# Reordered start-up loads and an activation-table preload in the projection phase; the causal mask of the fox probabilities moved from a PSUM add to a GpSimd select on the exponentials

A Trainium2 kernel in raw Bass, reviewed for correctness before it was run.

## The reference

~~~python
import math
import jax, jax.numpy as jnp
from jax import lax
import numpy as np
D_MODEL = 1024
BATCH = 1
SEQ = 2048
DEPTH = 1
DEC_BATCH = 8
DEC_SEQ = 16
PAST_LEN = 1024
CHUNK = 64
Q_BLOCK = 128
HD = 64
FOX_HEADS = 8
FOX_WIDTH = FOX_HEADS * HD
DIFF_HEADS = 4
DIFF_WIDTH = DIFF_HEADS * 2 * HD
N_BUCKETS = 32
MAX_DISTANCE = 128
NORM_EPS = 1e-6
SCALE = HD ** -0.5
NEG_INF = -1e30
_SIZES = (FOX_WIDTH, FOX_WIDTH, FOX_WIDTH, FOX_WIDTH, FOX_HEADS,
          DIFF_WIDTH, DIFF_WIDTH, DIFF_WIDTH, DIFF_WIDTH, D_MODEL, D_MODEL)
IN_WIDTH = sum(_SIZES)
SPLIT_POINTS = tuple(sum(_SIZES[:i + 1]) for i in range(len(_SIZES) - 1))
kernel_name = "fox_diffattn_gated_hybrid_stream_step"
def rmsnorm(x, g):
    xf = x.astype(jnp.float32)
    y = xf * lax.rsqrt(jnp.mean(xf * xf, axis=-1, keepdims=True) + NORM_EPS) * g.astype(jnp.float32)
    return y.astype(x.dtype)
def t5_bucket(rel):
    nb = N_BUCKETS // 2
    side = jnp.where(rel > 0, nb, 0)
    n = jnp.abs(rel)
    max_exact = nb // 2
    large = max_exact + (jnp.log(jnp.maximum(n, 1).astype(jnp.float32) / max_exact)
                         / math.log(MAX_DISTANCE / max_exact) * (nb - max_exact)).astype(jnp.int32)
    large = jnp.minimum(large, nb - 1)
    return side + jnp.where(n < max_exact, n, large)
def sweep_queries(fn, qpos, *q_args):
    T = qpos.shape[0]
    if T <= Q_BLOCK or T % Q_BLOCK != 0:
        return fn(qpos, *q_args)
    nb = T // Q_BLOCK
    blk = lambda a: jnp.moveaxis(a.reshape(a.shape[0], nb, Q_BLOCK, *a.shape[2:]), 1, 0)
    out = lax.map(lambda args: fn(*args), (qpos.reshape(nb, Q_BLOCK),) + tuple(blk(a) for a in q_args))
    out = jnp.moveaxis(out, 0, 1)
    return out.reshape(out.shape[0], T, *out.shape[3:])
def _layer(x, past_fk, past_fv, past_fl, past_dk, past_dv, norm_g, w_in, b_f,
           lq1, lk1, lq2, lk2, subln_g, w_up_f, w_up_d, w_o, rel_bias, lambda_init):
    B, T, _ = x.shape
    P = past_fk.shape[1]
    dt = x.dtype
    f32 = jnp.float32
    h = rmsnorm(x, norm_g)
    proj = h @ w_in
    fq, fk, fv, fz, fl, dq, dk, dv, dz, ga, gb = jnp.split(proj, SPLIT_POINTS, axis=-1)
    fq = fq.reshape(B, T, FOX_HEADS, HD)
    fk = fk.reshape(B, T, FOX_HEADS, HD)
    fv = fv.reshape(B, T, FOX_HEADS, HD)
    logf = jax.nn.log_sigmoid((fl + b_f).astype(f32))
    dq = dq.reshape(B, T, DIFF_HEADS, 2, HD)
    dk = dk.reshape(B, T, DIFF_HEADS, 2, HD)
    dv = dv.reshape(B, T, DIFF_HEADS, 2 * HD)
    qpos = P + jnp.arange(T, dtype=jnp.int32)
    kpos = jnp.arange(P + T, dtype=jnp.int32)
    kf = jnp.concatenate([past_fk, fk], axis=1).astype(f32)
    vf = jnp.concatenate([past_fv, fv], axis=1).astype(f32)
    cum = lax.cumsum(jnp.concatenate([past_fl.astype(f32), logf], axis=1), axis=1)
    ck = jnp.swapaxes(cum, 1, 2)
    cq = cum[:, P:]
    def fox_block(qp, q, c):
        s = jnp.einsum('bqhd,bkhd->bhqk', q.astype(f32), kf) * SCALE
        s = s + jnp.swapaxes(c, 1, 2)[..., :, None] - ck[:, :, None, :]
        s = jnp.where(kpos[None, :] <= qp[:, None], s, NEG_INF)
        p = jax.nn.softmax(s, axis=-1)
        return jnp.einsum('bhqk,bkhd->bqhd', p, vf)
    of = sweep_queries(fox_block, qpos, fq, cq)
    kd = jnp.concatenate([past_dk, dk], axis=1).astype(f32)
    vd = jnp.concatenate([past_dv, dv], axis=1).astype(f32)
    lam = (jnp.exp(jnp.sum(lq1.astype(f32) * lk1.astype(f32)))
           - jnp.exp(jnp.sum(lq2.astype(f32) * lk2.astype(f32))) + lambda_init)
    table = rel_bias.astype(f32)
    def diff_block(qp, q):
        s = jnp.einsum('bqhmd,bkhmd->bhmqk', q.astype(f32), kd) * SCALE
        bias = table[t5_bucket(kpos[None, :] - qp[:, None])]
        s = s + jnp.transpose(bias, (2, 0, 1))[None, :, None]
        mask = (kpos[None, :] // CHUNK) <= (qp[:, None] // CHUNK)
        s = jnp.where(mask, s, NEG_INF)
        p = jax.nn.softmax(s, axis=-1)
        a = p[:, :, 0] - lam * p[:, :, 1]
        return jnp.einsum('bhqk,bkhe->bqhe', a, vd)
    od = sweep_queries(diff_block, qpos, dq)
    od = rmsnorm(od, subln_g) * (1.0 - lambda_init)
    yf = of.reshape(B, T, FOX_WIDTH).astype(dt) * jax.nn.silu(fz)
    yd = od.reshape(B, T, DIFF_WIDTH).astype(dt) * jax.nn.silu(dz)
    merged = jax.nn.sigmoid(ga) * (yf @ w_up_f) + jax.nn.sigmoid(gb) * (yd @ w_up_d)
    out = x + merged @ w_o
    return out, (fk, fv, logf.astype(dt), dk, dv)
def setup_inputs(seed: int = 0) -> dict:
    key = jax.random.key(seed)
    ks = jax.random.split(key, 24)
    nrm = lambda k, shape, s=1.0: jax.random.normal(k, shape, jnp.float32) * s
    return {
        "x_prompt": nrm(ks[0], (BATCH, SEQ, D_MODEL)),
        "x_sample": nrm(ks[1], (DEC_BATCH, DEC_SEQ, D_MODEL)),
        "cache_fox_k": nrm(ks[2], (DEPTH, DEC_BATCH, PAST_LEN, FOX_HEADS, HD)),
        "cache_fox_v": nrm(ks[3], (DEPTH, DEC_BATCH, PAST_LEN, FOX_HEADS, HD)),
        "cache_fox_logf": jax.nn.log_sigmoid(3.0 + nrm(ks[4], (DEPTH, DEC_BATCH, PAST_LEN, FOX_HEADS))),
        "cache_diff_k": nrm(ks[5], (DEPTH, DEC_BATCH, PAST_LEN, DIFF_HEADS, 2, HD)),
        "cache_diff_v": nrm(ks[6], (DEPTH, DEC_BATCH, PAST_LEN, DIFF_HEADS, 2 * HD)),
        "norm_in_g": 1.0 + nrm(ks[7], (DEPTH, D_MODEL), 0.05),
        "w_in": nrm(ks[8], (DEPTH, D_MODEL, IN_WIDTH), D_MODEL ** -0.5),
        "b_forget": 3.0 + nrm(ks[9], (DEPTH, FOX_HEADS), 0.5),
        "lambda_q1": nrm(ks[10], (DEPTH, HD), 0.1),
        "lambda_k1": nrm(ks[11], (DEPTH, HD), 0.1),
        "lambda_q2": nrm(ks[12], (DEPTH, HD), 0.1),
        "lambda_k2": nrm(ks[13], (DEPTH, HD), 0.1),
        "subln_g": 1.0 + nrm(ks[14], (DEPTH, 2 * HD), 0.05),
        "w_up_fox": nrm(ks[15], (DEPTH, FOX_WIDTH, D_MODEL), FOX_WIDTH ** -0.5),
        "w_up_diff": nrm(ks[16], (DEPTH, DIFF_WIDTH, D_MODEL), DIFF_WIDTH ** -0.5),
        "w_o": nrm(ks[17], (DEPTH, D_MODEL, D_MODEL), D_MODEL ** -0.5),
        "rel_bias": nrm(ks[18], (N_BUCKETS, DIFF_HEADS), 0.5),
        "final_norm_g": 1.0 + nrm(ks[19], (D_MODEL,), 0.05),
    }
def reference(x_prompt, x_sample, cache_fox_k, cache_fox_v, cache_fox_logf, cache_diff_k, cache_diff_v,
              norm_in_g, w_in, b_forget, lambda_q1, lambda_k1, lambda_q2, lambda_k2, subln_g,
              w_up_fox, w_up_diff, w_o, rel_bias, final_norm_g):
    hp, hs = x_prompt, x_sample
    Bp = x_prompt.shape[0]
    dt = x_prompt.dtype
    new_p, new_s = [], []
    for l in range(DEPTH):
        lambda_init = 0.8 - 0.6 * math.exp(-0.3 * l)
        w = (norm_in_g[l], w_in[l], b_forget[l], lambda_q1[l], lambda_k1[l], lambda_q2[l], lambda_k2[l],
             subln_g[l], w_up_fox[l], w_up_diff[l], w_o[l], rel_bias, lambda_init)
        hp, st_p = _layer(hp,
                          jnp.zeros((Bp, 0, FOX_HEADS, HD), dt), jnp.zeros((Bp, 0, FOX_HEADS, HD), dt),
                          jnp.zeros((Bp, 0, FOX_HEADS), dt),
                          jnp.zeros((Bp, 0, DIFF_HEADS, 2, HD), dt), jnp.zeros((Bp, 0, DIFF_HEADS, 2 * HD), dt),
                          *w)
        hs, st_s = _layer(hs, cache_fox_k[l], cache_fox_v[l], cache_fox_logf[l], cache_diff_k[l], cache_diff_v[l], *w)
        new_p.append(st_p)
        new_s.append(st_s)
    y_prompt = rmsnorm(hp, final_norm_g)
    y_sample = rmsnorm(hs, final_norm_g)
    stk = lambda states, i: jnp.stack([s[i] for s in states], axis=0)
    fox_k_p, fox_v_p, fox_logf_p, diff_k_p, diff_v_p = (stk(new_p, 0), stk(new_p, 1), stk(new_p, 2), stk(new_p, 3), stk(new_p, 4))
    fox_k_s, fox_v_s, fox_logf_s, diff_k_s, diff_v_s = (stk(new_s, 0), stk(new_s, 1), stk(new_s, 2), stk(new_s, 3), stk(new_s, 4))
    return (y_prompt, y_sample, fox_k_p, fox_v_p, fox_logf_p, diff_k_p, diff_v_p,
            fox_k_s, fox_v_s, fox_logf_s, diff_k_s, diff_v_s)
_drawn_inputs = setup_inputs
def setup_inputs(seed=0):
    import zlib
    import numpy as np
    out = dict(_drawn_inputs(seed))
    spreads = {}
    factors = {'cache_fox_logf': 4.818, 'lambda_q1': 8.0, 'lambda_q2': 3.144, 'subln_g': 4.587}
    for name, (base, spread) in spreads.items():
        noise = np.random.default_rng([zlib.crc32(name.encode()), seed]).standard_normal(out[name].shape)
        drawn = base * np.exp(spread * noise) if base else spread * noise
        out[name] = __import__('jax').numpy.asarray(drawn.astype(out[name].dtype))
    for name, factor in factors.items():
        out[name] = (out[name] * factor).astype(out[name].dtype)
    return out
~~~

## The kernel before

This version passed the check below.

Parts that the change does not touch are left out, as marked.

~~~python
import collections
import itertools
import math
from contextlib import ExitStack
import numpy as np
import concourse.bass as bass
from concourse import mybir
F32 = mybir.dt.float32
F32R = mybir.dt.float32r
BF16 = mybir.dt.bfloat16
ALU = mybir.AluOpType
ACT = mybir.ActivationFunctionType
AX = mybir.AxisListType
D_MODEL, SEQ, DEC_BATCH, DEC_SEQ, PAST = 1024, 2048, 8, 16, 1024
HD, FOX_HEADS, DIFF_HEADS = 64, 8, 4
WIDTH = 512
N_BUCKETS, MAX_DISTANCE = 32, 128
EPS = 1e-6
NEG = -1e30
LAMBDA_INIT = 0.8 - 0.6 * math.exp(-0.3 * 0)
P = 128
TOKENS = SEQ + DEC_BATCH * DEC_SEQ
TILES = TOKENS // P
PROMPT_TILES = SEQ // P
DK = D_MODEL // P
COL = dict(fq=0, fk=512, fv=1024, fz=1536, fl=2048, dq=2056, dk=2568, dv=3080, dz=3592, ga=4104, gb=5128)
# ... lines 27 to 30 left out
class Scope:
    def __init__(self, nc, ctx, prefix, keep):
        self.nc, self.ctx, self.prefix, self.keep = nc, ctx, prefix, keep
    def sb(self, name, shape, dt=F32):
        return self.ctx.enter_context(self.nc.sbuf_tensor(self.prefix + name, shape, dt))
    def ps(self, name, shape, dt=F32):
        return self.ctx.enter_context(self.nc.psum_tensor(self.prefix + name, shape, dt))
    def sem(self, name):
        sem = self.nc.alloc_semaphore(name=self.prefix + name)
        self.keep.append(sem)
        return sem
PASSES = [[(0, 512), (512, 512)], [(0, 384), (384, 384), (768, 384)]]
PASS_COLS = [1024, 1152]
PASS_PROMPT = [7, 9]
PAIRS = [(0, 4), (1, 5, 2, 6, 3, 7)]
def qkv(kinds, fts):
    return [(kind, COL[("d" if ft >= 4 else "f") + kind] + ft % 4 * P, ft) for ft in fts for kind in kinds]
COLUMNS = [("f", COL["fl"], 0)] + qkv("qkv", PAIRS[0])
# ... lines 49 to 51 left out
NT = len(COLUMNS)
NG = 2 * NT
def project(nc, d, keep, link):
    s = Scope(nc, None, "p_", keep)
    KT, KEYS, SEQS = KEY_TILES_S, PAST + DEC_SEQ, 4
# ... lines 57 to 88 left out
    with ExitStack() as space:
# ... lines 90 to 104 left out
        with ExitStack() as first:
            t_ = Scope(nc, first, "t_", keep)
            BH = DEC_BATCH * FOX_HEADS
# ... lines 108 to 113 left out
            rbw = t_.sb("rbw", [N_BUCKETS, DIFF_HEADS, P])
            hot = t_.sb("hot", [N_BUCKETS, 2, REL])
            wide = t_.sb("wide", [P, 2, DIFF_HEADS, REL])
            band = t_.sb("band", [P, 2, DIFF_HEADS, BAND])
# ... lines 118 to 124 left out
    yield
    const_in, eps_set = s.sem("const_in"), s.sem("eps_set")
    x_in = [s.sem(f"x_in{i}") for i in range(3)]
    squared, rooted, inverted, scaled = (s.sem(n) for n in ("squared", "rooted", "inverted", "scaled"))
# ... lines 129 to 136 left out
    f_act, f_dve, lf_out, lf_stored = s.sem("f_act"), s.sem("f_dve"), s.sem("lf_out"), s.sem("lf_stored")
    past_in, past_turned, line_made, new_in, nckS_stored = (s.sem(n) for n in (
        "past_in", "past_turned", "line_made", "new_in", "nckS_stored"))
    bucket_in, rbw_made, wide_ready, wide_taken, wide_out, band_in, band_step, band_stored = (s.sem(n) for n in (
        "bucket_in", "rbw_made", "wide_ready", "wide_taken", "wide_out", "band_in", "band_step", "band_stored"))
    lfT_in, cum_step, nck_stored = s.sem("lfT_in"), s.sem("cum_step"), s.sem("nck_stored")
    k_in = [s.sem(f"k_in{b}") for b in range(SEQS)]
    small_in, v_in, sel_in, set_made = s.sem("small_in"), s.sem("v_in"), s.sem("sel_in"), s.sem("set_made")
    scored, added, maxed, weighed = (s.sem(n) for n in ("scored", "added", "maxed", "weighed"))
    v_inverted, v_summed, rows_made, merged, o_made, o_stored = (s.sem(n) for n in (
        "v_inverted", "v_summed", "rows_made", "merged", "o_made", "o_stored"))
    finished = s.sem("finished")
    kind_of = lambda g: COLUMNS[g % NT][0]
    pass_of = lambda g: g // NT
    chunks = lambda g: PASSES[pass_of(g)]
    tiles_of = lambda p: PASS_COLS[p] // P
    evictor = lambda g: "act" if kind_of(g) in "qzg" else "dve"
    groups = lambda g: [(t0, min(4, tiles_of(pass_of(g)) - t0)) for t0 in range(0, tiles_of(pass_of(g)), 4)]
    def events():
        out = [("X", 0), ("LW", 0), ("X", 1), ("X", 2), ("LW", 1), ("N", 0), ("W", 0), ("N", 1)]
        def head(t):
            return [("H", t, 0), ("H", t, 1)]
        for t in range(4):
            if t + 3 < 8:
                out.append(("X", t + 3))
            out += [("N", t + 2)] if t + 2 < 8 else []
            out += head(t)
            if t == 1:
                out.append(("W", 1))
        out += [("M", 0, 0), ("X", 7), ("N", 6)] + head(4) + [("V", 0, 0), ("M", 1, 0), ("N", 7)] + head(5) + [("V", 1, 0)]
        out += head(6) + head(7) + [("M", 0, 1), ("V", 0, 1), ("LW", 2), ("M", 1, 1), ("V", 1, 1), ("W", 2), ("LW", 3), ("R", 1), ("S", 1)]
        side = collections.defaultdict(list)
        def at(g, c, *items):
            side[g, c].extend(items)
        at(2, 0, ("F", 0, 0), ("B0",))
        for i in range(8):
            at(2 + i // 2, i % 2, ("B1", i))
        at(2, 1, ("F", 0, 1))
        at(3, 0, ("F", 0, 2))
        at(4, 0, ("F", 0, 3))
# ... lines 177 to 191 left out
        at(NT + 10, 0, ("C3",))
        slot = lambda n: (NT + n // 3, n % 3)
        for n in range(UNITS):
            s0 = FIRST_SLOT + STRIDE * n
# ... lines 196 to 228 left out
    UNITS, FIRST_SLOT, STRIDE = 16, 4, 7
    EVENTS = events()
# ... lines 231 to 258 left out
    for g in rows_at:
        rows_before[g] = max([rows_at[o] for o in rows_at if o < g] + [0])
    last_chunk = lambda g: (g, len(chunks(g)) - 1)
    OP = 1152
    PASS0 = max(acc_at[a] for a in acc_at if a[0] < NT) + 1
    S_SMALL, S_V = 16 * 11, 16 * 5
# ... lines 265 to 271 left out
    def x_rows(t):
        if t == 7:
            return d["x_sample"].rearrange("b t m -> (b t) m")
        tile = t if t < 7 else t - 1
        return d["x_prompt"][0, tile * P:(tile + 1) * P, :]
    def h_cols(t):
        p = t // 8 if t < 8 else 1
        at = t if p == 0 else t - 8
        return p, slice(at * P, (at + 1) * P)
    def prompt_cols(p):
        return slice(0, 7 * P) if p == 0 else slice(7 * P, SEQ)
    def sync(sp):
        sp.dma_start(ident[:], d["ident"]).then_inc(const_in, 16)
        sp.dma_start(bias, d["b_forget"].rearrange("a h -> h a")).then_inc(const_in, 16)
        for ev_ in EVENTS:
            what = ev_[0]
            if what == "X":
                t = ev_[1]
                if t >= 3:
                    sp.wait_ge(scaled, t - 2)
                sp.dma_start(x[:, t % 3, :], x_rows(t)).then_inc(x_in[t % 3], 16)
                if t == 0:
                    sp.dma_start(gain[:], d["norm_in_g"].to_broadcast([P, D_MODEL])).then_inc(const_in, 16)
            elif what == "LW":
                g = ev_[1]
                if g >= 2:
                    sp.wait_ge(lo_made, g - 1)
                col = COLUMNS[g % NT][1]
                sp.dma_start(raw[:, g % 2], d["w_in"][0, :, col:col + P].rearrange("(k p) n -> p k n", p=P)).then_inc(w_in_[g % 2], 16)
                if g == 1:
                    sp.dma_start(rb[:], d["rel_bias"]).then_inc(bucket_in, 16)
                    sp.dma_start(hot[:], d["buckets"]).then_inc(bucket_in, 16)
                    for b in range(DEC_BATCH):
                        sp.dma_start(past[:, :, b, :], d["cache_fox_logf"][0, b].rearrange("(t p) h -> p t h", p=P)).then_inc(past_in, 16)
            elif what == "S":
                g = ev_[1]
                kind, p, ft = kind_of(g), pass_of(g), COLUMNS[g % NT][2]
                n_p = PASS_PROMPT[p] * P
                if kind in "zg":
                    sp.wait_ge(taken["act"], taken_at[last_chunk(g)])
                    dst = d[kind + "T"]
                    sp.dma_start(dst[ft, :, prompt_cols(p)], ev[:, g % 2, 0:n_p]).then_inc(stored[g % 2], 16)
                    if p == 0:
                        sp.dma_start(dst[ft, :, SEQ:TOKENS], ev[:, g % 2, n_p:n_p + P]).then_inc(stored[g % 2], 16)
                elif kind in "qk":
                    sp.wait_ge(taken[evictor(g)], taken_at[last_chunk(g)])
# ... lines 318 to 461 left out
    def evict(eng, g, c):
# ... lines 463 to 480 left out
        elif kind == "f":
            last = nc.vector.tensor_scalar(fl[pass_of(g)][:, at:at + n], src[0:FOX_HEADS], bias, None, ALU.add)
        else:
            last = nc.vector.tensor_copy(dst, src)
        last.then_inc(taken[evictor(g)], 1)
    def gpsimd(pool):
        for ev_ in EVENTS:
            if ev_[0] == "R":
# ... lines 489 to 493 left out
                    pool.wait_ge(split_stored, 32 * (n - 1))
                src = ev[:, g % 2, 0:n_p]
                nc.gpsimd.tensor_scalar(ev_hi[:, 0:n_p], src, 1.0, 1.0, ALU.mult, ALU.mult).then_inc(split_hi_made, 1)
                pool.wait_ge(split_hi_made, n)
                nc.gpsimd.tensor_tensor(ev_lo[:, 0:n_p], src, ev_hi[:, 0:n_p].bitcast(F32), ALU.subtract).then_inc(split_lo_made, 1)
                pool.wait_ge(split_lo_made, n)
            elif ev_[0] == "ATT":
                if ev_[1] == ("I", 0):
                    quiet(pool)
                link["attention"]["gpsimd"](pool, [ev_[1]])
        pool.wait_ge(finished, 1)
    def scalar(act):
        act.wait_ge(eps_set, 2)
        for ev_ in EVENTS:
            what = ev_[0]
            if what == "W":
                g = ev_[1]
                act.wait_ge(w_in_[g % 2], 16 * (g // 2 + 1))
                if g >= 2:
                    act.wait_ge(summed, acc_at[last_chunk(g - 2)] + 1)
                nc.scalar.copy(w_hi[g % 2][:], raw[:, g % 2]).then_inc(hi_made, 1)
            elif what == "N":
                t = ev_[1]
                act.wait_ge(x_in[t % 3], 16 * (t // 3 + 1))
                if t >= 2:
# ... lines 519 to 521 left out
                act.wait_ge(squared, t + 1)
                nc.scalar.activation(root[:, t:t + 1], ms[:, t:t + 1], ACT.Sqrt, bias=eps).then_inc(rooted, 1)
            elif what == "H":
                t, half = ev_[1:]
# ... lines 526 to 556 left out
            elif what == "Q":
                n = ev_[1]
                act.wait_ge(maxed, n + 1)
                if n:
                    act.wait_ge(turned, turn_at["E", n - 1, 2] + 1)
                    act.wait_ge(v_inverted, n)
                nc.scalar.activation(e_s[:], tab[:, 0:KEYS], ACT.Exp, bias=s_stat[:, 0:1], accum_out=s_stat[:, 1:2]).then_inc(weighed, 1)
            elif what == "C1":
                act.wait_ge(past_turned, 2)
                nc.scalar.copy(line[:, 0:PAST], tab[0:BH, 0:PAST]).then_inc(line_made, 1)
    def vector(dve):
        nc.vector.memset(eps, EPS).then_inc(eps_set, 1)
        nc.vector.memset(one, 1.0).then_inc(eps_set, 1)
        dve.wait_ge(const_in, 48)
        for ev_ in EVENTS:
            what = ev_[0]
# ... lines 573 to 628 left out
            elif what == "B0":
                dve.wait_ge(bucket_in, 32)
                nc.vector.tensor_copy(rbw[:], rb[:].rearrange("b (h a) -> b h a", a=1)
                                      .to_broadcast([N_BUCKETS, DIFF_HEADS, P])).then_inc(rbw_made, 1)
# ... lines 633 to 636 left out
            elif what == "C1":
                dve.wait_ge(line_made, 1)
                dve.wait_ge(new_in, 16 * DEC_BATCH)
                nc.vector.tensor_copy(cumS[:, 0:1], line[:, 0:1]).then_inc(line_made, 1)
                dve.wait_ge(line_made, 2)
                nc.vector.tensor_tensor_scan(cumS[:], one[0:BH].to_broadcast([BH, PAST + DEC_SEQ]), line[:], 0.0,
                                             ALU.mult, ALU.subtract).then_inc(line_made, 2)
            elif what == "B3":
                i = ev_[1]
                if i == 0:
                    dve.wait_ge(band_in, 16 * 2 * DIFF_HEADS)
                    nc.vector.memset(band[0:HD, 0, :, BAND - HD:BAND], NEG)
                    nc.vector.memset(band[HD:P, 1, :, 0:HD], NEG).then_inc(band_step, 1)
                    dve.wait_ge(band_step, 1)
                    nc.vector.tensor_copy(part[0][:], band[:]).then_inc(band_step, 1)
# ... lines 652 to 689 left out
            elif what == "Q":
# ... lines 691 to 693 left out
                if not diff:
                    tail = add[:, PAST:KEYS]
                    nc.vector.tensor_tensor(tail, tail, causal, ALU.add).then_inc(added, 1)
                    dve.wait_ge(added, 2 * n + 1)
                dve.wait_ge(scored, n + 1)
# ... lines 699 to 736 left out
    def tensor(pe):
        pe.wait_ge(const_in, 48)
        def turn_slot(ev_):
            n = turn_at[ev_]
# ... lines 741 to 743 left out
        for ev_ in EVENTS:
# ... lines 745 to 847 left out
            elif what == "B1":
# ... lines 849 to 851 left out
                else:
                    pe.wait_ge(wide_taken, i)
                nc.tensor.matmul(tab[:, 1024:1024 + REL], rbw[:, i % 4, :], hot[:, i // 4, :], start=True, stop=True).then_inc(wide_ready, 1)
            elif what == "C0":
                half = ev_[1]
                pe.wait_ge(past_in, 16 * DEC_BATCH)
                for t in range(4 * half, 4 * half + 4):
                    last = nc.tensor.transpose(tab[0:BH, t * P:(t + 1) * P], past[:, t, :, :].rearrange("p b h -> p (b h)"), ident[:])
# ... lines 860 to 863 left out
MERGE_N = 384
MERGE_EVEN = 5
MERGE_LAST = TOKENS - MERGE_EVEN * MERGE_N
N_DIFF = 4
STAGED = 8
def merge(nc, d, keep, link):
    s = Scope(nc, None, "e_", keep)
    N = MERGE_N
    HALF = D_MODEL // 2
# ... lines 873 to 880 left out
    with ExitStack() as space:
# ... lines 882 to 899 left out
        U = [[s.ps(f"U{i}{j}", [P, 512]) for j in range(2)] for i in range(2)]
# ... lines 901 to 917 left out
    CH = MERGE_EVEN + 1
# ... lines 919 to 921 left out
    ROWS = [(c, tt) for c in range(CH) for tt in range(rows_of(c))]
    row_at = {r: n for n, r in enumerate(ROWS)}
    WEIGHTS = [(h, k) for h in range(2) for k in range(DK)]
    NW = len(WEIGHTS)
    NH = NW // 2
# ... lines 927 to 1006 left out
    EARLY = early()
    EVENTS = events()
    Y_KIND = [("d", 0), ("d", 1), ("f", 0), ("f", 1), ("d", 2), ("f", 2), ("d", 3), ("f", 3)]
# ... lines 1010 to 1031 left out
    def sync(sp, events):
        att = link["attention"]
        for ev_ in events:
            what = ev_[0]
            if what == "I":
                sp.dma_start(gcol, d["subln_g"].rearrange("a p -> p a")).then_inc(const_in, 16)
                att["pair_done"](sp)
            elif what == "LW":
# ... lines 1040 to 1070 left out
            elif what == "LG":
# ... lines 1072 to 1076 left out
                for side in range(2):
                    sp.dma_start(pair[:, dt % 2, side, 0:width(c)], d["gT"][side * DK + dt, :, tokens(c)]).then_inc(pair_in[dt % 2], 16)
    def gpsimd(pool, events):
        for ev_ in events:
            if ev_[0] == "I":
                nc.gpsimd.memset(eps, EPS).then_inc(const_set, 1)
                nc.gpsimd.memset(ones[:], 1.0 / P).then_inc(const_set, 1)
                pool.dma_start(gain[:], d["final_norm_g"].rearrange("(a n) -> a n", a=1).to_broadcast([P, D_MODEL])).then_inc(gain_in, 16)
            elif ev_[0] == "W":
                n = ev_[1]
                if n < NH:
                    pool.wait_ge(raw_in[n % STAGED], 16)
                    nc.gpsimd.tensor_scalar(up_part(up_hi, n), staged(n), 1.0, 1.0, ALU.mult, ALU.mult).then_inc(up_hi_pool, 1)
                    pool.wait_ge(up_hi_pool, n + 1)
                else:
# ... lines 1092 to 1110 left out
    def scalar(act, events):
        for ev_ in events:
# ... lines 1113 to 1133 left out
            elif what == "MN":
# ... lines 1135 to 1137 left out
                act.wait_ge(mean_made, g + 1)
                nc.scalar.activation(bank, bank, ACT.Ln, bias=eps).then_inc(logged, 1)
                act.wait_ge(logged, g + 1)
                nc.scalar.activation(bank, bank, ACT.Exp, scale=-0.5).then_inc(rooted, 1)
# ... lines 1142 to 1169 left out
    def vector(dve, events):
        for ev_ in events:
            what = ev_[0]
            if what == "SQ" and ev_[1:] == (0, 0):
                dve.wait_ge(const_in, 16)
                nc.vector.tensor_scalar(gcol, gcol, 1.0 - LAMBDA_INIT, None, ALU.mult).then_inc(gcol_set, 1)
                dve.wait_ge(gcol_set, 1)
# ... lines 1177 to 1306 left out
KEY_TILES_S = PAST // P
BAND = 2 * P
REL = 3 * P
# ... lines 1310 to 1321 left out
QUERIES = 4 * P
BLOCKS = SEQ // QUERIES
CHUNK_KEYS = 1024
def prompt_attention(nc, d, keep, link):
    s = Scope(nc, None, "a_", keep)
    MAPS = 2
    FT = 8
    pair_of = lambda f: f // 2 + 4 * (f % 2)
    ROW_C = HD + 2
    E_SLOTS, W_SLOTS = 6, 3
    with ExitStack() as space:
        s.ctx = space
        maps = [[[s.sb(f"{n}_0{m}", [P, SEQ], F32R) for m in range(MAPS)] for n in ("q1", "k1", "q2", "k2")]]
    yield
    with ExitStack() as space:
        s.ctx = space
        with ExitStack() as small:
            s.ctx = small
            with ExitStack() as early:
                lam_prod = Scope(nc, early, "a_", keep).sb("lam_prod", [P, 2, HD])
            nmax, total = s.sb("nmax", [P, 2, 2, 8]), s.sb("total", [P, 2, 2, 8])
            nm, gap, log_sum, const = (s.sb(n, [P, 2, 8]) for n in ("nm", "gap", "log_sum", "const"))
            scaled_sum = s.sb("scaled_sum", [P, 2, 8])
            c_hi, c_lo = s.sb("c_hi", [8, P], F32R), s.sb("c_lo", [8, P], F32R)
            ident, ident16 = s.sb("ident", [P, P]), s.sb("ident16", [P, P], BF16)
            lam_in, lam = s.sb("lam_in", [P, 4, HD]), s.sb("lam", [P, 8])
            causal = s.sb("causal", [P, 2, P], BF16)
            v = [s.sb("v0", [P, PROMPT_TILES, P])]
            link["v0"] = v[0]
        s.ctx = space
        s.sb("space", [P, 6 * D_MODEL])
        maps.append([[s.sb(f"{n}_1{m}", [P, SEQ], F32R) for m in range(MAPS)] for n in ("q1", "k1", "q2", "k2")])
        q1, k1, q2, k2 = ([maps[f][n] for f in range(2)] for n in range(4))
        e = s.sb("e", [P, E_SLOTS, MAPS, QUERIES])
        w = s.sb("w", [P, W_SLOTS, QUERIES])
        o = s.sb("o", [P, 2, QUERIES])
        v.append(s.sb("v1", [P, PROMPT_TILES, P]))
        band = s.sb("band", [P, 2, 3, BAND], BF16)
        sa = [s.ps(f"sa{i}", [P, CHUNK_KEYS]) for i in range(2)]
        cT = s.ps("cT", [P, 512])
        op = s.ps("op", [P, QUERIES])
        sb_ = [s.ps(f"sb{m}", [P, QUERIES]) for m in range(MAPS)]
    yield
    maps_in = [[s.sem(f"maps_in{f}{m}") for m in range(MAPS)] for f in range(2)]
    side_in, v_in = ([s.sem(f"{n}{f}") for f in range(2)] for n in ("side_in", "v_in"))
    const_in, const_set = s.sem("const_in"), s.sem("const_set")
    ones_set, causal_set = [s.sem(f"ones_set{f}") for f in range(2)], s.sem("causal_set")
    a_scored, a_maxed, a_summed = s.sem("a_scored"), s.sem("a_maxed"), s.sem("a_summed")
    f_dve, f_act, c_turned = s.sem("f_dve"), s.sem("f_act"), s.sem("c_turned")
    c_in = [s.sem(f"c_in{i}") for i in range(2)]
    b_scored, e_made, w_made, multiplied = (s.sem(n) for n in ("b_scored", "e_made", "w_made", "multiplied"))
    o_made = s.sem("o_made")
    stored = [s.sem(f"stored{i}") for i in range(2)]
    NB = FT * BLOCKS
    A_UNITS = []
    B_UNITS = []
    for b in range(NB):
        Q = b % BLOCKS
        for t in range(4):
            for m in range(MAPS):
                for c in range(1 + Q // 2):
                    A_UNITS.append((b, m, t, c))
        B_UNITS += [(b, kt) for kt in range(4 * Q + 4)]
    NA, NU = len(A_UNITS), len(B_UNITS)
    NUF = NU // FT
    is_diff = lambda b: b // BLOCKS % 2 == 1
    n_diff = list(itertools.accumulate([0] + [is_diff(b) for b, kt in B_UNITS]))
    a_width = lambda a: min(CHUNK_KEYS, (4 * (a[0] % BLOCKS) + a[2] + 1) * P - CHUNK_KEYS * a[3])
    a_first = {b: min(i for i, a in enumerate(A_UNITS) if a[0] == b) for b in range(NB)}
    a_last = {b: max(i for i, a in enumerate(A_UNITS) if a[0] == b) for b in range(NB)}
    b_first = {b: min(i for i, u in enumerate(B_UNITS) if u[0] == b) for b in range(NB)}
    b_last = {b: max(i for i, u in enumerate(B_UNITS) if u[0] == b) for b in range(NB)}
    two = lambda b: b % BLOCKS >= 2
    dve_at, act_at = {}, {}
    for b in range(NB):
        for step in (["min", "gap", "scale", "add"] if two(b) else []) + ["const", "hi", "lo"]:
            dve_at[b, step] = len(dve_at) + 1
        for step in (["exp"] if two(b) else []) + ["ln"]:
            act_at[b, step] = len(act_at) + 1
    def side_total(f):
        return 16 * (6 if f % 2 else 2) * (f // 2 + 1)
    LEAD = 9
    STEP = 300
    a_work = list(itertools.accumulate([0] + [a_width(unit) + STEP for unit in A_UNITS]))
    RATE = 1.04 * a_work[NA] / NU
    FINISH = ["X", 0, 1, 2, None, None, 3, 4]
    def events():
        head = [[] for _ in range(HEAD_FIRST + HEAD_SLOTS)]
        head[0] += [("I", 0)]
        for n in range(6 * MAPS):
            head[1 + n] += [("LM", 0, n // 6, n % 6)]
        head[4] += [("LS", 0)]
        head[6 * MAPS - 1] += [("I", 2)]
        head[6 * MAPS + 1] += [("LV", 0)]
        head[HEAD_FIRST] += [("I", 3)]
        out, finish = [], []
# ... lines 1418 to 1481 left out
    HEAD_FIRST, HEAD_SLOTS = 15, 12
    HEAD, EVENTS = events()
    def valid(u):
        b, kt = B_UNITS[u]
        return slice(max(0, kt - 4 * (b % BLOCKS)) * P, QUERIES)
# ... lines 1487 to 1495 left out
    def sync(sp, events):
        def load_side(f):
# ... lines 1498 to 1502 left out
            else:
                if f == 0:
                    sp.wait_ge(ones_set[0], 4)
                for m in range(MAPS):
                    sp.dma_start(k2[z][m][HD:HD + 2, :].bitcast(F32), d["nck"][f + m]).then_inc(side_in[z], 16)
# ... lines 1508 to 1520 left out
        def load(f):
            load_side(f)
            for m in range(MAPS):
                for n in range(6):
                    load_map(f, m, n)
            load_v(f)
        for ev in events:
            if ev == ("I", 0):
                sp.dma_start(ident[:], d["ident"]).then_inc(const_in, 16)
                for n, name in enumerate(("lambda_q1", "lambda_k1", "lambda_q2", "lambda_k2")):
                    sp.dma_start(lam_in[:, n, :], d[name].to_broadcast([P, HD])).then_inc(const_in, 16)
            elif ev[0] == "MERGE":
                link["merge"]["sync"](sp, [ev[1]])
# ... lines 1534 to 1545 left out
            elif ev[0] == "O":
                b = ev[1]
                f, Q = b // BLOCKS, b % BLOCKS
                sp.wait_ge(o_made, b + 1)
                sp.dma_start(d["oT"][pair_of(f), :, Q * QUERIES:(Q + 1) * QUERIES], o[:, b % 2, :]).then_inc(stored[b % 2], 16)
    def gpsimd(pool, events):
        for ev in events:
            if ev == ("I", 0):
                for m in range(MAPS):
                    nc.gpsimd.memset(k2[0][m][HD:HD + 4, :].bitcast(F32), 1.0).then_inc(ones_set[0], 1)
                    nc.gpsimd.memset(q2[0][m][HD:HD + 4, :].bitcast(F32), 1.0).then_inc(ones_set[0], 1)
                pool.wait_ge(ones_set[0], 4)
                nc.gpsimd.memset(causal[:], 0.0).then_inc(causal_set, 1)
                pool.wait_ge(causal_set, 1)
                nc.gpsimd.affine_select(out=causal[:, 0], in_=causal[:, 0], compare_op=ALU.is_ge, fill=NEG, base=0,
                                        pattern=[[-1, P]], channel_multiplier=1).then_inc(causal_set, 1)
                nc.gpsimd.affine_select(out=causal[:, 1], in_=causal[:, 1], compare_op=ALU.is_ge, fill=NEG, base=0,
                                        pattern=[[1, P]], channel_multiplier=-1).then_inc(causal_set, 1)
            elif ev == ("I", 1):
                for m in range(MAPS):
                    nc.gpsimd.memset(k2[1][m][HD:HD + 4, :].bitcast(F32), 1.0).then_inc(ones_set[1], 1)
                    nc.gpsimd.memset(q2[1][m][HD:HD + 4, :].bitcast(F32), 1.0).then_inc(ones_set[1], 1)
                pool.wait_ge(ones_set[1], 4)
                for m in range(MAPS):
                    nc.gpsimd.memset(k2[1][m][HD:HD + 2, :].bitcast(F32), 0.0).then_inc(ones_set[1], 1)
            elif ev[0] == "MERGE":
                link["merge"]["gpsimd"](pool, [ev[1]])
            elif ev[0] == "F" and ev[2] == 4:
                b = ev[1]
                f, Q = b // BLOCKS, b % BLOCKS
                pool.wait_ge(f_dve, dve_at[b, "lo"])
                for m in range(MAPS):
                    for r, part in enumerate((c_hi, c_lo)):
                        pool.dma_start(q2[f % 2][m][ROW_C + r:ROW_C + r + 1, Q * QUERIES:(Q + 1) * QUERIES].bitcast(F32),
                                     part[4 * m:4 * m + 4, :].bitcast(F32)).then_inc(c_in[b % 2], 16)
    def scalar(act, events):
        for ev in events:
            if ev == ("I", 1):
                nc.scalar.preload_act_table_set("natural_log_exp_and_others")
            elif ev[0] == "MERGE":
                link["merge"]["scalar"](act, [ev[1]])
            elif ev == ("I", 2):
                act.wait_ge(const_in, 16 * 5)
                nc.scalar.copy(ident16[:], ident[:]).then_inc(const_set, 1)
                act.wait_ge(const_set, 3)
                nc.scalar.activation(lam[:, 2:3], lam[:, 0:1], ACT.Exp).then_inc(const_set, 1)
                nc.scalar.activation(lam[:, 3:4], lam[:, 1:2], ACT.Exp).then_inc(const_set, 1)
            elif ev[0] == "X":
# ... lines 1594 to 1597 left out
                col = 4 * m + t
                nc.scalar.activation(scores_of(ev[1]), scores_of(ev[1]), ACT.Exp, bias=nmax[:, b % 2, c, col:col + 1],
                                     accum_out=total[:, b % 2, c, col:col + 1]).then_inc(a_summed, 1)
            elif ev[0] == "F":
# ... lines 1602 to 1615 left out
            elif ev[0] == "E":
                u = ev[1]
                cols = valid(u)
                for m in range(MAPS):
                    act.wait_ge(b_scored, 2 * u + m + 1)
                    if m == 0 and u >= E_SLOTS:
                        if is_diff(B_UNITS[u - E_SLOTS][0]):
                            act.wait_ge(w_made, n_diff[u - E_SLOTS + 1])
                        else:
                            act.wait_ge(multiplied, u - E_SLOTS + 1)
                    nc.scalar.activation(e[:, u % E_SLOTS, m, cols], sb_[m][:, cols], ACT.Exp).then_inc(e_made, 1)
    def vector(dve, events):
        for ev in events:
            if ev == ("I", 2):
                dve.wait_ge(const_in, 16 * 5)
                for n in range(2):
                    nc.vector.tensor_tensor_reduce(out=lam_prod[:, n, :], in0=lam_in[:, 2 * n, :], in1=lam_in[:, 2 * n + 1, :],
# ... lines 1633 to 1675 left out
            elif ev[0] == "W" and is_diff(B_UNITS[ev[1]][0]):
                u = ev[1]
                cols = valid(u)
                dve.wait_ge(e_made, 2 * u + 2)
                dve.wait_ge(multiplied, u - W_SLOTS + 1)
                nc.vector.scalar_tensor_tensor(w[:, u % W_SLOTS, cols], e[:, u % E_SLOTS, 1, cols], lam[:, 5:6],
                                               e[:, u % E_SLOTS, 0, cols], ALU.mult, ALU.add).then_inc(w_made, 1)
            elif ev[0] == "O":
                b = ev[1]
# ... lines 1685 to 1688 left out
    def tensor(pe, events):
        def scores_a(a):
# ... lines 1691 to 1693 left out
            if (b % BLOCKS, t, c) == (0, 0, 0):
# ... lines 1695 to 1697 left out
                if f == 1:
                    pe.wait_ge(ones_set[1], 6)
            if a >= 2:
                pe.wait_ge(a_summed, a - 1)
            qs = slice(tile * P, (tile + 1) * P)
            for half, (b0, n_b) in enumerate(banks(a_width(A_UNITS[a]))):
# ... lines 1704 to 1707 left out
                for kt in range(tile + 1):
                    at = kt * P - k0
                    if is_diff(b) and tile - 1 <= kt <= tile and 0 <= at < n_b:
                        if kt == tile and kt * P > k0:
                            continue
                        n_m = 2 * P if kt < tile and at + 2 * P <= n_b else P
                        c0 = (kt - tile + 1) * P
                        adds += [(slice(at, at + n_m), band[:, 0, n, c0:c0 + n_m]) for n in range(3)]
                    elif not is_diff(b) and kt == tile and 0 <= at < n_b:
                        adds.append((slice(at, at + P), causal[:, 0]))
                nc.tensor.matmul(out, q1[z][m][:, qs], k1[z][m][:, k0:k0 + wide], start=True, stop=False)
                for cols, msk in adds:
                    nc.tensor.matmul(out[:, cols], ident16[:], msk, start=False, stop=False)
                last = nc.tensor.matmul(out, q2[z][m][0:ROW_C, qs], k2[z][m][0:ROW_C, k0:k0 + wide], start=False, stop=True)
            last.then_inc(a_scored, 1)
        def scores_b(u):
            b, kt = B_UNITS[u]
            f, Q = b // BLOCKS, b % BLOCKS
            z = f % 2
            if u == b_first[b]:
# ... lines 1728 to 1731 left out
            for m in range(MAPS):
                if u:
                    pe.wait_ge(e_made, 2 * u + m - 1)
                out = sb_[m][:, c0:QUERIES]
                qs = slice(Q * QUERIES + c0, (Q + 1) * QUERIES)
                nc.tensor.matmul(out, k1[z][m][:, ks], q1[z][m][:, qs], start=True, stop=False)
                if is_diff(b) and kt >= 4 * Q - 1:
                    t0 = kt - 4 * Q
                    lo, hi = max(t0, 0) * P, min(t0 + 2, 4) * P
                    for n in range(3):
                        nc.tensor.matmul(sb_[m][:, lo:hi], ident16[:], band[:, 1, n, lo - t0 * P:hi - t0 * P],
                                         start=False, stop=False)
                elif not is_diff(b) and kt >= 4 * Q:
                    nc.tensor.matmul(sb_[m][:, r * P:(r + 1) * P], ident16[:], causal[:, 1], start=False, stop=False)
                nc.tensor.matmul(out, k2[z][m][0:ROW_C + 2, ks], q2[z][m][0:ROW_C + 2, qs], start=False,
                                 stop=True).then_inc(b_scored, 1)
        def product(u):
            b, kt = B_UNITS[u]
            z, Q = b // BLOCKS % 2, b % BLOCKS
            if is_diff(b):
                pe.wait_ge(w_made, n_diff[u + 1])
            else:
                pe.wait_ge(e_made, 2 * u + 2)
            if kt == 0 and b % BLOCKS == 0:
                pe.wait_ge(v_in[z], 16 * (b // BLOCKS // 2 + 1))
            if kt == 0 and b:
                pe.wait_ge(o_made, b)
            final = kt - 4 * Q == 3
            cols = valid(u)
            if is_diff(b):
                last = nc.tensor.matmul(op[:, cols], v[z][:, kt, :], w[:, u % W_SLOTS, cols], start=(kt == 0), stop=final)
            else:
                for m in range(MAPS):
                    last = nc.tensor.matmul(op[m * HD:(m + 1) * HD, cols], v[z][:, kt, m * HD:(m + 1) * HD],
                                            e[:, u % E_SLOTS, m, cols], start=(kt == 0), stop=final)
            last.then_inc(multiplied, 1)
        for ev in events:
            if ev == ("I", 3):
                pe.wait_ge(ones_set[0], 4)
                pe.wait_ge(const_in, 16 * 5)
                pe.wait_ge(const_set, 7)
                pe.wait_ge(causal_set, 3)
            elif ev[0] == "MERGE":
                link["merge"]["tensor"](pe, [ev[1]])
            elif ev[0] == "A":
                scores_a(ev[1])
            elif ev[0] == "B":
                scores_b(ev[1])
            elif ev[0] == "V":
                product(ev[1])
            elif ev[0] == "F" and ev[2] == 3:
                b = ev[1]
                pe.wait_ge(f_dve, dve_at[b, "const"])
                nc.tensor.transpose(cT[0:8, 0:P], const[:, 0, :], ident[:]).then_inc(c_turned, 1)
    def finish(sp):
        for n in range(2):
# ... lines 1788 to 1791 left out
    def first_stored(sp):
        sp.wait_ge(stored[0], 16 * ((NB - BLOCKS) // 2 + 1))
    def scores_free(pe):
        pe.wait_ge(a_summed, NA)
# ... lines 1796 to 1801 left out
    link["attention"] = dict(pair_done=pair_done, first_stored=first_stored, scores_free=scores_free, done=done,
                             head=HEAD, sync=sync, gpsimd=gpsimd, scalar=scalar, vector=vector, tensor=tensor)
    yield dict(rest=EVENTS, finish=finish)
def sample_rows():
    out = np.zeros((P, 3 * HD + 1 + DEC_SEQ), np.float32)
    for r in range(P):
# ... lines 1808 to 1810 left out
        out[r, 3 * HD] = m
        out[r, 3 * HD + 2 + t:] = NEG
    return out
SCRATCH = dict(q_hi=(8, P, SEQ), q_lo=(8, P, SEQ), k_hi=(8, P, SEQ), k_lo=(8, P, SEQ),
# ... lines 1815 to 1818 left out
INPUTS = ["x_prompt", "x_sample", "cache_fox_k", "cache_fox_v", "cache_fox_logf", "cache_diff_k", "cache_diff_v",
          "norm_in_g", "w_in", "b_forget", "lambda_q1", "lambda_k1", "lambda_q2", "lambda_k2", "subln_g",
          "w_up_fox", "w_up_diff", "w_o", "rel_bias", "final_norm_g"]
OUTPUTS = [("y_prompt", (SEQ, D_MODEL), (1, SEQ, D_MODEL)), ("y_sample", (P, D_MODEL), (DEC_BATCH, DEC_SEQ, D_MODEL))]
# ... lines 1823 to 1828 left out
def attend(nc, d, keep):
    link = {}
    with ExitStack() as ctx:
# ... lines 1832 to 1834 left out
        ctx.enter_context(nc.sbuf_tensor("shared", [P, 16 * D_MODEL], F32))
# ... lines 1836 to 1873 left out
def kernel(**inputs):
# ... lines 1875 to 1881 left out
    d = {name[3:]: nc.dram_tensor(name, a.shape, mybir.dt.from_np(a.dtype), kind="ExternalInput").ap()
         for name, a in arrays.items()}
    for name, shape, _ in OUTPUTS:
        d[name] = nc.dram_tensor(f"out_{name}", shape, F32, kind="ExternalOutput").ap()
    for name, shape in SCRATCH.items():
        d[name] = nc.dram_tensor(f"scratch_{name}", shape, F32, kind="Internal").ap()
    d["band"] = nc.dram_tensor("scratch_band", (2, DIFF_HEADS, 3, P, BAND), BF16, kind="Internal").ap()
# ... lines 1889 to 1892 left out
~~~

## The change

The start of the kernel is shortened by loading the first activation rows ahead of the constants, by delaying the second weight column and the small bias-table and cache loads until they are needed, and by preloading the square-root activation table. In the second pass of prompt attention, the fox heads no longer add a mask tile to the scores through an extra TensorE matmul per map. GpSimd instead zeroes the forbidden half of each diagonal 128 by 128 square of `e` for both maps in one `affine_select`, and the product matmul waits for that on a new semaphore, `e_masked`. The transposed mask tile is dropped from `causal`.

~~~diff
--- before.py
+++ after.py
@@ -152,16 +152,18 @@
     tiles_of = lambda p: PASS_COLS[p] // P
     evictor = lambda g: "act" if kind_of(g) in "qzg" else "dve"
     groups = lambda g: [(t0, min(4, tiles_of(pass_of(g)) - t0)) for t0 in range(0, tiles_of(pass_of(g)), 4)]
     def events():
-        out = [("X", 0), ("LW", 0), ("X", 1), ("X", 2), ("LW", 1), ("N", 0), ("W", 0), ("N", 1)]
+        out = [("X", 0), ("X", 1), ("LW", 0), ("X", 2), ("N", 0), ("W", 0), ("N", 1)]
         def head(t):
             return [("H", t, 0), ("H", t, 1)]
         for t in range(4):
             if t + 3 < 8:
                 out.append(("X", t + 3))
             out += [("N", t + 2)] if t + 2 < 8 else []
             out += head(t)
+            if t == 0:
+                out.append(("LW", 1))
             if t == 1:
                 out.append(("W", 1))
         out += [("M", 0, 0), ("X", 7), ("N", 6)] + head(4) + [("V", 0, 0), ("M", 1, 0), ("N", 7)] + head(5) + [("V", 1, 0)]
         out += head(6) + head(7) + [("M", 0, 1), ("V", 0, 1), ("LW", 2), ("M", 1, 1), ("V", 1, 1), ("W", 2), ("LW", 3), ("R", 1), ("S", 1)]
@@ -280,10 +282,8 @@
         return p, slice(at * P, (at + 1) * P)
     def prompt_cols(p):
         return slice(0, 7 * P) if p == 0 else slice(7 * P, SEQ)
     def sync(sp):
-        sp.dma_start(ident[:], d["ident"]).then_inc(const_in, 16)
-        sp.dma_start(bias, d["b_forget"].rearrange("a h -> h a")).then_inc(const_in, 16)
         for ev_ in EVENTS:
             what = ev_[0]
             if what == "X":
                 t = ev_[1]
@@ -291,19 +291,21 @@
                     sp.wait_ge(scaled, t - 2)
                 sp.dma_start(x[:, t % 3, :], x_rows(t)).then_inc(x_in[t % 3], 16)
                 if t == 0:
                     sp.dma_start(gain[:], d["norm_in_g"].to_broadcast([P, D_MODEL])).then_inc(const_in, 16)
+                    sp.dma_start(ident[:], d["ident"]).then_inc(const_in, 16)
+                    sp.dma_start(bias, d["b_forget"].rearrange("a h -> h a")).then_inc(const_in, 16)
+                elif t == 7:
+                    sp.dma_start(rb[:], d["rel_bias"]).then_inc(bucket_in, 16)
+                    sp.dma_start(hot[:], d["buckets"]).then_inc(bucket_in, 16)
+                    for b in range(DEC_BATCH):
+                        sp.dma_start(past[:, :, b, :], d["cache_fox_logf"][0, b].rearrange("(t p) h -> p t h", p=P)).then_inc(past_in, 16)
             elif what == "LW":
                 g = ev_[1]
                 if g >= 2:
                     sp.wait_ge(lo_made, g - 1)
                 col = COLUMNS[g % NT][1]
                 sp.dma_start(raw[:, g % 2], d["w_in"][0, :, col:col + P].rearrange("(k p) n -> p k n", p=P)).then_inc(w_in_[g % 2], 16)
-                if g == 1:
-                    sp.dma_start(rb[:], d["rel_bias"]).then_inc(bucket_in, 16)
-                    sp.dma_start(hot[:], d["buckets"]).then_inc(bucket_in, 16)
-                    for b in range(DEC_BATCH):
-                        sp.dma_start(past[:, :, b, :], d["cache_fox_logf"][0, b].rearrange("(t p) h -> p t h", p=P)).then_inc(past_in, 16)
             elif what == "S":
                 g = ev_[1]
                 kind, p, ft = kind_of(g), pass_of(g), COLUMNS[g % NT][2]
                 n_p = PASS_PROMPT[p] * P
@@ -502,8 +504,9 @@
                     quiet(pool)
                 link["attention"]["gpsimd"](pool, [ev_[1]])
         pool.wait_ge(finished, 1)
     def scalar(act):
+        nc.scalar.preload_act_table_set("sqrt_and_friends")
         act.wait_ge(eps_set, 2)
         for ev_ in EVENTS:
             what = ev_[0]
             if what == "W":
@@ -1344,9 +1347,9 @@
             scaled_sum = s.sb("scaled_sum", [P, 2, 8])
             c_hi, c_lo = s.sb("c_hi", [8, P], F32R), s.sb("c_lo", [8, P], F32R)
             ident, ident16 = s.sb("ident", [P, P]), s.sb("ident16", [P, P], BF16)
             lam_in, lam = s.sb("lam_in", [P, 4, HD]), s.sb("lam", [P, 8])
-            causal = s.sb("causal", [P, 2, P], BF16)
+            causal = s.sb("causal", [P, 1, P], BF16)
             v = [s.sb("v0", [P, PROMPT_TILES, P])]
             link["v0"] = v[0]
         s.ctx = space
         s.sb("space", [P, 6 * D_MODEL])
@@ -1369,8 +1372,9 @@
     a_scored, a_maxed, a_summed = s.sem("a_scored"), s.sem("a_maxed"), s.sem("a_summed")
     f_dve, f_act, c_turned = s.sem("f_dve"), s.sem("f_act"), s.sem("c_turned")
     c_in = [s.sem(f"c_in{i}") for i in range(2)]
     b_scored, e_made, w_made, multiplied = (s.sem(n) for n in ("b_scored", "e_made", "w_made", "multiplied"))
+    e_masked = s.sem("e_masked")
     o_made = s.sem("o_made")
     stored = [s.sem(f"stored{i}") for i in range(2)]
     NB = FT * BLOCKS
     A_UNITS = []
@@ -1384,8 +1388,10 @@
         B_UNITS += [(b, kt) for kt in range(4 * Q + 4)]
     NA, NU = len(A_UNITS), len(B_UNITS)
     NUF = NU // FT
     is_diff = lambda b: b // BLOCKS % 2 == 1
+    on_edge = lambda b, kt: not is_diff(b) and kt >= 4 * (b % BLOCKS)
+    n_edge = list(itertools.accumulate([0] + [on_edge(b, kt) for b, kt in B_UNITS]))
     n_diff = list(itertools.accumulate([0] + [is_diff(b) for b, kt in B_UNITS]))
     a_width = lambda a: min(CHUNK_KEYS, (4 * (a[0] % BLOCKS) + a[2] + 1) * P - CHUNK_KEYS * a[3])
     a_first = {b: min(i for i, a in enumerate(A_UNITS) if a[0] == b) for b in range(NB)}
     a_last = {b: max(i for i, a in enumerate(A_UNITS) if a[0] == b) for b in range(NB)}
@@ -1558,10 +1564,8 @@
                 nc.gpsimd.memset(causal[:], 0.0).then_inc(causal_set, 1)
                 pool.wait_ge(causal_set, 1)
                 nc.gpsimd.affine_select(out=causal[:, 0], in_=causal[:, 0], compare_op=ALU.is_ge, fill=NEG, base=0,
                                         pattern=[[-1, P]], channel_multiplier=1).then_inc(causal_set, 1)
-                nc.gpsimd.affine_select(out=causal[:, 1], in_=causal[:, 1], compare_op=ALU.is_ge, fill=NEG, base=0,
-                                        pattern=[[1, P]], channel_multiplier=-1).then_inc(causal_set, 1)
             elif ev == ("I", 1):
                 for m in range(MAPS):
                     nc.gpsimd.memset(k2[1][m][HD:HD + 4, :].bitcast(F32), 1.0).then_inc(ones_set[1], 1)
                     nc.gpsimd.memset(q2[1][m][HD:HD + 4, :].bitcast(F32), 1.0).then_inc(ones_set[1], 1)
@@ -1569,8 +1573,19 @@
                 for m in range(MAPS):
                     nc.gpsimd.memset(k2[1][m][HD:HD + 2, :].bitcast(F32), 0.0).then_inc(ones_set[1], 1)
             elif ev[0] == "MERGE":
                 link["merge"]["gpsimd"](pool, [ev[1]])
+            elif ev[0] == "E" and on_edge(*B_UNITS[ev[1]]):
+                u = ev[1]
+                pool.wait_ge(e_made, 2 * u + 2)
+                if n_edge[u]:
+                    pool.wait_ge(e_masked, n_edge[u])
+                else:
+                    pool.wait_ge(ones_set[1], 6)
+                at = valid(u).start
+                square = e[:, u % E_SLOTS, :, at:at + P]
+                nc.gpsimd.affine_select(out=square, in_=square, compare_op=ALU.is_ge, fill=0.0, base=0,
+                                        pattern=[[0, MAPS], [1, P]], channel_multiplier=-1).then_inc(e_masked, 1)
             elif ev[0] == "F" and ev[2] == 4:
                 b = ev[1]
                 f, Q = b // BLOCKS, b % BLOCKS
                 pool.wait_ge(f_dve, dve_at[b, "lo"])
@@ -1740,10 +1755,8 @@
                     lo, hi = max(t0, 0) * P, min(t0 + 2, 4) * P
                     for n in range(3):
                         nc.tensor.matmul(sb_[m][:, lo:hi], ident16[:], band[:, 1, n, lo - t0 * P:hi - t0 * P],
                                          start=False, stop=False)
-                elif not is_diff(b) and kt >= 4 * Q:
-                    nc.tensor.matmul(sb_[m][:, r * P:(r + 1) * P], ident16[:], causal[:, 1], start=False, stop=False)
                 nc.tensor.matmul(out, k2[z][m][0:ROW_C + 2, ks], q2[z][m][0:ROW_C + 2, qs], start=False,
                                  stop=True).then_inc(b_scored, 1)
         def product(u):
             b, kt = B_UNITS[u]
@@ -1751,8 +1764,10 @@
             if is_diff(b):
                 pe.wait_ge(w_made, n_diff[u + 1])
             else:
                 pe.wait_ge(e_made, 2 * u + 2)
+                if on_edge(b, kt):
+                    pe.wait_ge(e_masked, n_edge[u + 1])
             if kt == 0 and b % BLOCKS == 0:
                 pe.wait_ge(v_in[z], 16 * (b // BLOCKS // 2 + 1))
             if kt == 0 and b:
                 pe.wait_ge(o_made, b)
@@ -1769,9 +1784,9 @@
             if ev == ("I", 3):
                 pe.wait_ge(ones_set[0], 4)
                 pe.wait_ge(const_in, 16 * 5)
                 pe.wait_ge(const_set, 7)
-                pe.wait_ge(causal_set, 3)
+                pe.wait_ge(causal_set, 2)
             elif ev[0] == "MERGE":
                 link["merge"]["tensor"](pe, [ev[1]])
             elif ev[0] == "A":
                 scores_a(ev[1])
~~~

## The check

The check is the build for the chip, then a run in the instruction-level simulator with its race detector on. The run must end, and the outputs must be finite and agree with the reference within bounds. The ways it can end:

A. it passes
B. a data race: two accesses to the same memory (SBUF, PSUM or DRAM) that nothing orders, a PSUM bank conflict among them
C. a semaphore race: a wait that different increments can meet, or an increment or clear that is not ordered with a wait and can change what the wait sees
D. deadlock or hang: instructions wait on each other for ever, whether the build finds the cycle, the simulator stops, or the run times out
E. NaN or inf turns up in an output or on the way
F. wrong values: finite, but they differ from the reference by more than the check allows
G. a read of memory that was never written or still holds another tile's data, or an access out of bounds
H. the build refuses the kernel: no space, an operand or instruction that the hardware rules do not allow, or a check of the builder such as low-precision accumulation
I. the chip stops the program with an error

## The review, before the run

**Mask on `e` (largest change).** ACT writes slot `u % E_SLOTS` for both maps, two `e_made` increments per unit.
- Pool waits `e_made, 2 * u + 2`, so both maps are complete before the in-place select.
- PE waits `e_masked, n_edge[u + 1]`, which counts edge units up to and including `u`.
- Pool waits `e_masked, n_edge[u]` before each select after the first. The increments are therefore strictly ordered, and no later one can satisfy an earlier wait.

**Slot reuse.** For a fox occupant, ACT waits `multiplied, u - E_SLOTS + 1`. That product has itself waited for the select, so ACT's overwrite follows both Pool's write and PE's read. Diff slots are never masked, and DVE's `W` reads only diff slots.

**Geometry.** An edge means `kt >= 4 * (b % BLOCKS)`, so `valid(u).start` is `(kt - 4Q) * P`, at most 384. The square ends by column 512 and ACT has written all of it. The pattern `[[0, MAPS], [1, P]]` with multiplier -1 keeps q - k >= 0, the same sense as the removed `causal[:, 1]`. Later query tiles need no mask.

**Numerics.** The row sum comes from the A pass, which still adds `causal[:, 0]`, so zeroing `e` is equivalent to exp(-1e30). Unmasked exponents can now be positive, because cq - ck > 0 for k > q. With forget biases near 3, the decay over 127 keys is roughly 10 to 30. Together with a score of a few units, exp stays near 1e16 at most, well inside fp32, and the select replaces it before PE reads it.

**PSUM group in `scores_b`.** The first matmul keeps `start=True` and the last keeps `stop=True` over the same columns. Removing the middle add leaves a valid group.

**`causal`.** One memset and one select give `causal_set` 2, matching the new wait. The visible remaining reader uses index 0. The tensor shrinks by 256 bytes, so `v0` moves down but stays inside the old footprint of `small`; `link["v0"]` carries the tensor itself.

**Deadlock.** Pool walks the same event list as the other engines.
- `E` u depends on ACT in the same event, and `V` u follows it.
- `F` step 4 already gated PE through `c_in`, so Pool was already on the critical chain.
- The visible merge gate `first_stored` needs block 28. The last edge units belong to f = 6, blocks 24 to 27.
- The first edge waits `ones_set[1], 6`, which needs `("I", 1)` earlier in Pool's list. That placement is in omitted lines. `("I", 1)` fills the second map set and preloads the Ln/Exp table, and `e` lies beyond that map set, so it should open the later phase. The increments total 4 + 2 = 6.

**Start-up order.** SP now issues X0, X1, LW0, X2, X3, LW1, X4.
- X3 waits for `scaled` 1, which needs nothing from LW1.
- `W 1` comes after head(1), behind LW1.
- `const_in` still totals 48, and DVE and PE wait for all 48.
- `rb`, `hot` and `past` load at X7, where SP waits `scaled` 5. `B0` is at (2, 0), after X7, and waits 32. `C0` waits 16 * 8. The counts are unchanged.

**Semaphores.** One more is allocated. The visible lists stay below the 256 on the core, of which some are reserved.

**Least trusted place.** `preload_act_table_set("sqrt_and_friends")` names a set that the Trainium skill's "ScalarE: Activation LUTs" page does not list; it gives `sqrt_and_others`. If the builder looks the name up and does not find it, the build stops there. The page's list is only a sample, and so irregular a name looks copied from the real table. If it is known, the preload only affects timing, since the loads that later functions need are still placed.

Chances: A 74%, B 4%, C 2%, D 5%, E 1%, F 2%, G 1%, H 10%, I 1%.
Forecast: A

## The result

The version passed the check. It also gave the right result on a Trainium2 chip.

## An earlier try

An earlier version of this change failed with a data race:

~~~text
RaceCondition: Serialization hazard (Pool instruction with Q7 core 0 writing SBUF partitions 64-79 then Pool instruction with Q7 core 4 writing SBUF partitions 64-79): the earlier instruction is Pool instruction #89 and engine Pool is only synchronized with Pool instructions through #87 when the current instruction issues; two Q7 cores both reading, or both writing, the same 16 SBUF partitions at the same time can corrupt data and hang the Pool engine (seen on trn2 hardware). Make the Pool engine wait for the earlier instruction's completion before it issues the current one.
Earlier instruction:
I-1936 :  PL Memset out=[dt.float32@a_k2_11_set+131072:[[2048, 2], [1, 2048]]] mode=Const constant=0  update:S[a_ones_set1]++1
Current instruction:
I-1938 :  PL TensorScalarAffineSelect wait:S[a_e_made]>=2 out=[dt.float32@a_e_set:[[6144, 128], [512, 2], [1, 128]]] in=[R[Pool_zero], dt.float32@a_e_set:[[6144, 128], [512, 2], [1, 128]]] base=0 pattern=[[0, 2], [1, 128]] channel_multiplier=-1 compare_op=AluOpType.is_ge fill_value=nan  update:S[a_e_masked]++1
~~~

From that version to this one:

~~~diff
--- before.py
+++ after.py
@@ -1571,18 +1571,22 @@
                     nc.gpsimd.memset(q2[1][m][HD:HD + 4, :].bitcast(F32), 1.0).then_inc(ones_set[1], 1)
                 pool.wait_ge(ones_set[1], 4)
                 for m in range(MAPS):
                     nc.gpsimd.memset(k2[1][m][HD:HD + 2, :].bitcast(F32), 0.0).then_inc(ones_set[1], 1)
             elif ev[0] == "MERGE":
                 link["merge"]["gpsimd"](pool, [ev[1]])
             elif ev[0] == "E" and on_edge(*B_UNITS[ev[1]]):
                 u = ev[1]
                 pool.wait_ge(e_made, 2 * u + 2)
+                if n_edge[u]:
+                    pool.wait_ge(e_masked, n_edge[u])
+                else:
+                    pool.wait_ge(ones_set[1], 6)
                 at = valid(u).start
                 square = e[:, u % E_SLOTS, :, at:at + P]
                 nc.gpsimd.affine_select(out=square, in_=square, compare_op=ALU.is_ge, fill=0.0, base=0,
                                         pattern=[[0, MAPS], [1, P]], channel_multiplier=-1).then_inc(e_masked, 1)
             elif ev[0] == "F" and ev[2] == 4:
                 b = ev[1]
                 f, Q = b // BLOCKS, b % BLOCKS
                 pool.wait_ge(f_dve, dve_at[b, "lo"])
                 for m in range(MAPS):
~~~

## Which parts matter

Each of these was run through the same check:

- the change without its part at lines 284 to 295 (from `sp.dma_start(ident[:], d["ident"]).then_inc(const_in, 16)`) of the kernel before: deadlocked ("DeadlockException: Deadlock detected! / simulate(): machine quiescent with 51 timeline(s) still parked — deadlock: /   core 0 I-11033: parked on DeviceAcquire { device: Engine { engine: PE, component: WAIT_STAGE }, role: OTHER, parts: DeviceParts { mask: 65535, mode: 0 } }")
- the change without its part at lines 301 to 1348 (from `if g == 1:`) of the kernel before: passed the check
- the change without its part at lines 1562 to 1573 (from `nc.gpsimd.affine_select(out=causal[:, 1], in_=causal[:, 1], compare_op`) of the kernel before: was refused by the build ("IndexError: index 1 for dimension 1 is out of range [0, 1) for [128, 1, 128]. Note bass does not support negative indexing. /   line 1854, in attend: @block.gpsimd /   line 1856, in _: before["gpsimd"](pool)")

## Why

**Pool against itself.** This is the place that broke the earlier try. At `("I", 1)` Pool clears two rows of each second-set `k2` map with `nc.gpsimd.memset(k2[1][m][HD:HD + 2, :].bitcast(F32), 0.0)`. The output offset in the report, 131072, over a row of 2048 is partition 64, and the tool assigns that write to Q7 core 0. The select on `e` starts at partition 0, so core 4 writes partitions 64-79. The tensors differ but the partitions are the same, which the tool calls a hazard.

The selecting unit was u = 0: its wait is `a_e_made>=2`, which is `2 * u + 2`. Pool was synchronized only through instruction #87, and the memset was #89. This version adds `pool.wait_ge(ones_set[1], 6)` for the one unit where `n_edge[u]` is 0. `ones_set[1]` receives four increments from the ones and two from the zeros, so 6 covers both late memsets. A threshold of 5 would leave the second one open (not run). The `e_made` wait is no substitute, because it orders ACT before Pool and says nothing of Pool's own memset.

**`e`: ACT, Pool, PE, ACT.**
- ACT increments `e_made` once per map, so `2 * u + 2` means both maps are written before the in-place select.
- PE waits `pe.wait_ge(e_masked, n_edge[u + 1])`, the count that includes unit u. With `n_edge[u]` it could read the square before the select (not run).
- ACT reuses a fox slot after `act.wait_ge(multiplied, u - E_SLOTS + 1)`. That product already waited for the select, so Pool's write is ordered too.
- DVE's `W` touches only diff units, which are never masked.

**Geometry and numbers.** `valid(u).start` is at most 384 on an edge unit, so the 128 columns end by 512. The pattern `[[0, MAPS], [1, P]]` with multiplier -1 keeps q - k >= 0, the sense of the removed tile. The first pass still adds `causal[:, 0]`, so the normaliser is unchanged. The select replaces a forbidden value rather than scaling it, so a large exponential there never enters the product.

**Mask tile.** `causal` now has one plane, and the wait drops to `pe.wait_ge(causal_set, 2)`: one memset and one select. Left at 3, PE would wait for ever (not run). The run without the Pool part was refused with "index 1 for dimension 1 is out of range [0, 1)", because the old `causal[:, 1]` select came back against the smaller tile. That run stopped at the build, so it says nothing about the masking itself.

**Start-up loads.** The part at lines 284 to 295 holds both the moved constants and the new `elif t == 7:` loads. Without it the old loads under `if g == 1:` are still gone, so nothing in the printed code fills `rb`, `hot` or `past`. `dve.wait_ge(bucket_in, 32)` and `pe.wait_ge(past_in, 16 * DEC_BATCH)` then cannot be met, which fits the deadlock reported with PE parked. In the full version SP issues these loads at tile 7, before the `B0` side event at (2, 0). The constants follow tile 0, ahead of any SP wait, so `const_in` reaches 48 early.

**Preload.** The build accepted `sqrt_and_friends`. The run without the part at lines 301 to 1348, which holds the preload, the smaller `causal` and the removed `if g == 1:` loads, also passed. None of these three is needed for a pass.

**Not settled.** The earlier try lacked both the `ones_set[1]` wait and the `e_masked` wait between selects, and only the memset clash was reported. Whether the second wait is also required was not run. The change was never run without its new event order.

## On a chip

The version also gave the right result on a Trainium2 chip, but one right result does not show that an ordering hazard is absent; the tool message says the Q7 hazard it checks was seen on trn2 hardware. The speed of the new select is also left open: the Trainium skill's "SBUF — State Buffer" page says GpSimd shares SBUF ports with VectorE, and no timing is shown.

## The review in hindsight

The forecast was right. The deciding steps were the chain through `e`, namely "PE waits `e_masked, n_edge[u + 1]`" together with the slot-reuse argument, and the recount of `causal_set` to 2.

One real flaw remains. The line "The first edge waits `ones_set[1], 6`, which needs `("I", 1)` earlier in Pool's list" appears only as a deadlock risk. The review never asks what that wait protects, and it reads `e_masked, n_edge[u]` only as keeping increments in order. Pool was not checked against its own earlier instructions on other Q7 cores, which is exactly where the earlier try failed. The memset rows `HD:HD + 2` beside a select over all partitions would have shown it.

The least-trusted place, the name `sqrt_and_friends`, was harmless. The remark that the preload "only affects timing" fits the run that passed without it.

## What to carry to other kernels

When work moves to GpSimd, check each new Pool instruction against the Pool instructions before and after it, those with another start partition included, even when the tensors are different: program order does not order the eight Q7 cores, as the Trainium skill's "GPSIMD Engine Reference" says, and the tool rejects two cores both reading, or both writing, the same 16 partitions with nothing to order them. Order them with a wait on a semaphore the earlier instruction increments, at its full count. When loads move from one event to another, confirm that every semaphore they fed still has a producer; the run that kept the removal without the new place deadlocked.
